# A change to a kernel

A Trainium2 kernel in raw Bass. Each change is traced through the code before it is run; then its result is given, and at the end why.

## The inputs

From the reference program:

~~~python
D_MODEL = 1024
BATCH = 1
SEQ = 256
DEPTH = 2
HEAD_DIM = 64
A_HEADS = 8
B_HEADS = 4
C_HEADS = 4
A_WIDTH = A_HEADS * HEAD_DIM
B_WIDTH = B_HEADS * HEAD_DIM
C_WIDTH = C_HEADS * HEAD_DIM
MIX_WIDTH = A_WIDTH + B_WIDTH + C_WIDTH
MOBA_BLOCK = 256
MOBA_TOPK = 3
MOBA_QCHUNK = 128
RET_CHUNK = 256
MLSTM_CHUNK = 128
PAD_MULT = 256
CONV_K = 4
RMS_EPS = 1e-6
HEAD_NORM_EPS = 1e-5
ROPE_BASE = 10000.0
SPLIT_SIZES = [A_WIDTH] * 4 + [B_WIDTH] * 4 + [C_WIDTH] * 5 + [C_HEADS, C_HEADS]
N_IN = sum(SPLIT_SIZES)
DEPTH_2 = 1
GRID_W = 64
D_MIX = D_MODEL
N_Q_HEADS = 8
N_KV_HEADS = 2
GQA_GROUP = N_Q_HEADS // N_KV_HEADS
ATTN_W = N_Q_HEADS * HEAD_DIM
KV_W = N_KV_HEADS * HEAD_DIM
LRU_W = D_MIX - ATTN_W
LRU_BLOCKS = 8
LRU_BW = LRU_W // LRU_BLOCKS
LRU_C = 8.0
CONV_W = 4
CONV_PAD_L = 2
ROPE_THETA = 10000.0
ROPE_HALF = HEAD_DIM // 2
Q_BLOCK = 128
N_EXPERTS = 32
TOP_K = 4
D_FF = D_MODEL
SWIGLU_ALPHA = 1.702
SWIGLU_LIMIT = 7.0
MOE_BLOCK = 256
NORM_EPS = 1e-5
def setup_inputs(seed=0):
    out = dict(first_inputs(seed))
    for name, value in second_inputs(seed + 1).items():
        if name != "x":
            out[name + "_2"] = value
    return out
def setup_inputs(seed=0):
    import zlib
    import numpy as np
    out = dict(_drawn_inputs(seed))
    spreads = {}
    factors = {'b_gate_2': 8.0, 'b_up_2': 24.172, 'b_down_2': 8.0}
    for name, (base, spread) in spreads.items():
        noise = np.random.default_rng([zlib.crc32(name.encode()), seed]).standard_normal(out[name].shape)
        drawn = base * np.exp(spread * noise) if base else spread * noise
        out[name] = __import__('jax').numpy.asarray(drawn.astype(out[name].dtype))
    for name, factor in factors.items():
        out[name] = (out[name] * factor).astype(out[name].dtype)
    return out
~~~

## The kernel

This version passes the check below. Parts that the changes do not touch are left out, as marked.

~~~python
from contextlib import ExitStack
import numpy as np
import concourse.bass as bass
from concourse import mybir
F32 = mybir.dt.float32
I32 = mybir.dt.int32
U32 = mybir.dt.uint32
ALU = mybir.AluOpType
ACT = mybir.ActivationFunctionType
AX = mybir.AxisListType.X
P = 128
D = 1024
S = 256
TC = S // P
KC = D // P
HD = 64
DEPTH = 2
# ... lines 18 to 21 left out
E = 32
TOPK = 4
T = 32
# ... lines 25 to 36 left out
BLOCK2_TURNS = 6
GATE_UP_LOADS = [(w, h) for h in range(2) for w in ("w_gate_2", "w_up_2")]
DOWN_LOADS = [("w_down_2", h) for h in range(2)]
EXPERT_TURNS = len(GATE_UP_LOADS) + len(DOWN_LOADS)
TR_L, PJ_L, SC_L = 16, 18, 27
ARG_L, RES_L, POW_L = 8, 10, 4
# ... lines 43 to 48 stand in the diff
BIAS_ROUND = 4
MAX_BLOCKS = 64
PACK_DOWNS, PACK_COUNT = 64, 512
TABLE = MAX_BLOCKS + S // T
FIRST_EXPERTS = 2
N_ROWS1 = 28
# ... lines 55 to 71 left out
def shape_constants():
# ... lines 73 to 108 left out
    t["iota64"] = np.tile(np.arange(TABLE, dtype=f), (P, 1))
# ... lines 110 to 122 left out
def build(nc, ins, out):
    consts_at = ins["consts_at"]
    ctx = ExitStack()
    with ctx:
        def sb(name, shape, dt=F32):
            return ctx.enter_context(nc.sbuf_tensor(name, shape, dt))
        def sem(name):
            return ctx.enter_context(nc.semaphore(name))
        ring = sb("ring", [P, SLOTS + 2, SLOT])
# ... lines 132 to 136 left out
        const = sb("const", [P, ins["consts"].shape[1]])
        def K(name):
            a, n = consts_at[name]
            return const[:, a:a + n]
        ident, ones = K("ident"), K("ones")
        x_mem = sb("x_mem", [P, TC * D + 6 * CAUSAL + 8 * S + C_HEADS * CAUSAL])
        x_mem5, mem34 = x_mem[:, 0:TC * D + 6 * CAUSAL], x_mem[:, TC * D + 6 * CAUSAL:]
        x = x_mem5[:, 0:TC * D].rearrange("p (c d) -> p c d", c=TC)
        xn = sb("xn", [P, TC, D])
        hT = before(1, 0, (KC, S))
        yT = hT
        rows = sb("rows", [P, P])
        cols_all = sb("cols_all", [P, P])
        gb_all = sb("gb_all", [C_HEADS, DEPTH, 2])
        hw_all = before(1, 3072, (DEPTH, 2, 256))
        roww = sb("roww", [P, D])
        qkw = sb("qkw", [P, 2, HD])
        brout = sb("brout", [P, E])
        small = sb("small", [P, 256])
        wr = sb("wr", [P, KC, E])
        mem1 = sb("mem1", [P, 8 * S])
        mem2 = sb("mem2", [P, 4 * 260])
# ... lines 159 to 162 left out
        vC = sb("vC", [P, TC, C_HEADS, HD + 1])
        cg = sb("cg", [P, TC, 264])
# ... lines 165 to 199 left out
        ao = four(xn_flat[:, 4 * S:8 * S])
        sqL, sqA = gate[1][1], sq2
        neg2, sum2, half_b = small[:, 80:88], small[:, 88:96], small[:, 192:208]
        def score_banks(pair):
            return PJ[0:2] if pair == 1 else SC
        SCORES_ARG, ONE_MINUS_ARG = (5, 6, 8, 9), (7, 10)
# ... lines 206 to 212 stand in the diff
        hid_at = sb("hid_at", [P, MAX_BLOCKS], I32)
        at = [0]
        def piece(*shape):
            n = int(np.prod(shape))
# ... lines 217 to 224 stand in the diff
        of_expert = piece(TABLE)[0:2 * E, :]
        blocks_of, block_0, block_1, slot_0, mine = (piece(1)[0:2 * E, :] for _ in range(5))
        n_total = sb("n_total", [P, 1], I32)
        in_use = vC[:, :, :, :].rearrange("p c h d -> p (c h d)")
        quarter = [slice(T * q, T * (q + 1)) for q in range(Q)]
# ... lines 230 to 236 stand in the diff
        gates_down = const[2 * E:3 * E, free_at + D:free_at + D + S]
        xs_sb, xT, hT_sb, y_sb = (mem1[:, QD * i:QD * (i + 1)] for i in range(4))
        h_sb, g_sb = (mem1[0:2 * T, 512 * i:512 * (i + 1)] for i in (2, 3))
        hT_all = x_mem[:, SLOT:SLOT + HIDDEN * QD]
        u_sb, tanh_g = (const[0:2 * T, free_at + D + 512 * i:free_at + D + 512 * (i + 1)] for i in range(2))
        flat = lambda a: a[:, :, :].rearrange("p c n -> p (c n)")
        selg = flat(cg)[:, 0:TC * P].rearrange("p (c n) -> p c n", c=TC)
        gT = flat(cg)[:, TC * P:TC * P + S]
        sel = in_use[:, 0:TC * T].rearrange("p (c n) -> p c n", c=TC)
        bsel = in_use[0:2 * E, TC * T:TC * T + T]
        lower, spot_terms, key_row = (in_use[0:2 * E, 128 + E * i:128 + E * (i + 1)] for i in range(3))
        spread, at_spot, earlier = (in_use[0:E, 128 + E * i:128 + E * (i + 1)] for i in range(3, 6))
        over_of = in_use[0:2 * E, 128 + 6 * E:128 + 6 * E + S // T]
        key_col, rank, spot = (in_use[0:2 * E, 128 + 6 * E + S // T + i:129 + 6 * E + S // T + i] for i in range(3))
        weight_slot = [ring[:, n, :] for n in range(8)] + [x_mem5[:, 0:SLOT]]
        assert len(weight_slot) == RING
        bank = [ctx.enter_context(nc.psum_tensor(f"bank{i}", [P, 512], F32)) for i in range(8)]
        PJ, TR, SC = bank[0:4], bank[4:6], bank[6:8]
# ... lines 255 to 259 left out
        x_in, consts_in = [sem(f"x_in{c}") for c in range(TC)], sem("consts_in")
        rows_in = sem("rows_in")
        ident_in = sem("ident_in")
        params_in, roww_in = sem("params_in"), sem("roww_in")
        w_in_slot = [sem(f"w_in_slot{i}") for i in range(SLOTS + 2)]
        expert_in = [sem(f"expert_in{i}") for i in range(RING)]
        half_used, down_used = sem("half_used"), sem("down_used")
        banks_clear = sem("banks_clear")
        load_begun = sem("load_begun")
        x_ready, xh_ready, sq_ready = sem("x_ready"), sem("xh_ready"), sem("sq_ready")
        xn_ready = sem("xn_ready")
        xw_ready = sem("xw_ready")
        tr_ready, tr_used = sem("tr_ready"), sem("tr_used")
        pj_ready, pj_used = sem("pj_ready"), sem("pj_used")
        sc_ready, sc_used = sem("sc_ready"), sem("sc_used")
        out_ready = sem("out_ready")
        act_arg, act_res = sem("act_arg"), sem("act_res")
        pow_arg, pow_res = sem("pow_arg"), sem("pow_res")
        probs_ready = sem("probs_ready")
        decay_ready, decay_squared = sem("decay_ready"), sem("decay_squared")
        qkC_ready, rotB_ready = sem("qkC_ready"), sem("rotB_ready")
        yC_ready, yB_ready = sem("yC_ready"), sem("yB_ready")
        fills = sem("fills")
        dve_step = sem("dve_step")
        xc_ready, lru_w_in, lru_w_zero = sem("xc_ready"), sem("lru_w_in"), sem("lru_w_zero")
        qk_ready, lru_ready, y2_ready = sem("qk_ready"), sem("lru_ready"), sem("y2_ready")
        bias_in, bdown_in, wr_in = sem("bias_in"), sem("bdown_in"), sem("wr_in")
        mask_ready, gates_ready, count_ready = sem("mask_ready"), sem("gates_ready"), sem("count_ready")
        tables_ready, first_ready = sem("tables_ready"), sem("first_ready")
        x_used, bias_added, counts_0 = sem("x_used"), sem("bias_added"), sem("counts_0")
        spread_ready, at_spot_ready, earlier_ready = sem("spread_ready"), sem("at_spot_ready"), sem("earlier_ready")
# ... lines 291 to 296 stand in the diff
        class Steps:
            def __init__(self, eng, s, base=0):
                self.eng, self.s, self.base, self.n = eng, s, base, 0
            def go(self, i):
                i.then_inc(self.s, 1)
                self.n += 1
            def wait(self):
                self.eng.wait_ge(self.s, self.base + self.n)
            def do(self, i):
                self.go(i)
                self.wait()
# ... lines 308 to 331 left out
        def _(sp):
# ... lines 333 to 339 left out
            def slot_free(turn, l):
# ... lines 341 to 346 left out
                sp.sem_inc(load_begun, 1)
# ... lines 348 to 391 left out
            for n in range(RING):
                free_before_experts(n)
                sp.sem_inc(load_begun, 1)
                e, at = load_of(n)
                load_turn(slice(e, e + 1), at, n)
            def reload(one, first_n, turns):
                through, expert = {}, {}
                for n in range(first_n, first_n + turns):
                    e, at = load_of(n)
                    if e not in through:
                        through[e] = sp.value_load(n_through[0:1, one(e)], min_val=1, max_val=MAX_BLOCKS - 1)
# ... lines 403 to 410 left out
                    sp.sem_inc(load_begun, 1)
# ... lines 412 to 432 left out
        def _(pool):
# ... lines 434 to 467 left out
            pool.memset(y_sb, 0.0).then_inc(zeroed, 1)
            pool.memset(gT, 0.0).then_inc(zeroed, 1)
            pool.memset(h_sb, 0.0).then_inc(zeroed, 1)
# ... lines 471 to 478 left out
            blocks = pool.value_load(n_total[0:1, 0:1], min_val=E, max_val=MAX_BLOCKS - 1)
# ... lines 480 to 483 left out
        def _(act):
# ... lines 485 to 494 left out
            for l in range(DEPTH):
# ... lines 496 to 556 left out
                for c in range(2):
                    b = unit(12 + c)[:, :].rearrange("p (c s) -> p c s", c=2)
                    A(agT[:, 2 * c:2 * c + 2, :], b, ACT.Copy)
                    used(A(eg[:, 2 * c:2 * c + 2, :], b, ACT.Tanh, scale=0.5))
                softmax_exp(2)
                for c in range(2):
                    b = unit(14 + c)
                    used(A(rawB[:, 2 * c:2 * c + 2, :], b[:, :].rearrange("p (c s) -> p c s", c=2), ACT.Copy))
                softmax_exp(3)
                for c in range(TC):
                    b = unit(16 + c)
                    A(vgB[:, c, :], b[:, :], ACT.Copy)
# ... lines 569 to 598 left out
            for c in range(TC):
                b = unit2(c)
                A(qk[:, c, 8:10, :], b[:, 0:P].rearrange("p (g d) -> p g d", d=HD), ACT.Copy)
                used2(A(v2[:, c, :], b[:, P:2 * P], ACT.Copy))
            for c in range(2):
                b = unit2(2 + c)
                used2(A(lraw[:, 2 * c:2 * c + 2, 2:2 + S], b[:, :].rearrange("p (c s) -> p c s", c=2), ACT.Copy))
            for c in range(TC):
                b = unit2(4 + c)
                used2(A(qk[:, c, 0:8, :].rearrange("p (j g) d -> p g j d", g=2),
                        b[:, :].rearrange("p (g j d) -> p g j d", g=2, d=HD), ACT.Copy))
            for d in range(2):
                for g in range(2):
                    for h in range(2):
                        b = unit2(6 + 4 * d + 2 * g + h)
                        for j in range(2):
                            c = 2 * h + j
                            i = A(gate[d][g][:, c, :], b[:, S * j:S * (j + 1)], ACT.Tanh, scale=0.5,
                                  bias=half_b[:, 8 * g + 4 * d + c:8 * g + 4 * d + c + 1])
# ... lines 618 to 623 left out
            def exponentials(pair):
                act.wait_ge(act_arg, DEPTH * ARG_L + SCORES_ARG[pair])
                for j in range(2):
                    for c in range(TC):
                        n = 2 * j + c
                        i = A(p2[:, 2 * (pair % 2) + j, S * c:S * (c + 1)], score_banks(pair)[j][:, S * c:S * (c + 1)], ACT.Exp,
                              scale=SCALE, bias=neg2[:, 4 * (pair % 2) + n:4 * (pair % 2) + n + 1],
# ... lines 631 to 654 left out
            for q in range(Q):
                w2 = roww[quarter[q], :].rearrange("k (h p b c) -> k h b p c", h=2, b=2, c=2)[:, q // 2, q % 2, :, :]
                A(w2q[quarter[q], :].rearrange("k (p c) -> k p c", c=2), w2, ACT.Copy).then_inc(w2q_ready, 1)
            for c in range(TC):
# ... lines 659 to 661 left out
                if c == 0:
                    act.wait_ge(rows0_turned, 1)
                    A(hT[:, 0:4, 0:P], PJ[0][:, :].rearrange("p (k s) -> p k s", k=4), ACT.Copy).then_inc(hT0_ready, 1)
            A(expL[:, 0, 0:1], ones[:, 0:1], ACT.Exp).then_inc(exp_ready, 1)
            act.wait_ge(pow_res, DEPTH * POW_L + 5)
            for c in range(TC):
                i = A(xn[:, c, :], x[:, c, :], ACT.Copy, scale=small[:, 32 + c:33 + c])
            i.then_inc(xn_ready, 1)
            act.wait_ge(exp_ready, 1)
            arg2()
            for c in range(TC):
# ... lines 673 to 680 stand in the diff
                act.wait_ge(ex["ht"], j + 1)
                A(hT_all[:, bass.ds(at, QD)], src, ACT.Copy).then_inc(ex["ht_out"], 1)
            def gate_up(j):
                act.wait_ge(ex["g"], j + 1)
                act.wait_ge(ex["h"], j + 1)
                A(u_sb, UB[2 * T:4 * T, :], ACT.Copy).then_inc(ex["uc"], 1)
                act.wait_ge(ex["ht"], j + 1)
                A(xT, XTB, ACT.Copy).then_inc(ex["xt_out"], 1)
# ... lines 689 to 691 left out
            blocks = act.value_load(n_total[0:1, 0:1], min_val=E, max_val=MAX_BLOCKS - 1)
            with act.Fori(0, blocks) as j:
                gate_up(j)
            turned_hidden(blocks, LAST_HTB)
# ... lines 696 to 704 left out
            for h in range(2):
                part = slice(512 * h, 512 * (h + 1))
                i = A(xn[:, 0, part], xn[:, 0, part], ACT.Copy, scale=small[:, 32:33])
# ... lines 708 to 711 left out
        def _(pe):
# ... lines 713 to 732 left out
            pe.sem_inc(pj_ready, PJ_0)
            pe.sem_inc(out_ready, OUT_0)
# ... lines 735 to 737 left out
            tp(TR[1][:, 0:n], rows[0:n, :], ident[0:n, 0:n]).then_inc(tr_ready, 1)
            def turn_chunk(banks, c):
                for n in range(2):
# ... lines 741 to 743 left out
                    i.then_inc(tr_ready, 1)
            for l in range(DEPTH):
# ... lines 746 to 749 left out
                def tr(u):
                    pe.wait_ge(tr_used, l * TR_L + max(u, 1))
                    return TR[u % 2]
# ... lines 753 to 774 left out
                def a_turn(pair):
                    pe.wait_ge(probs_ready, l * 4 + (pair + 1))
                    for h in (2 * pair, 2 * pair + 1):
# ... lines 778 to 780 left out
                        i.then_inc(tr_ready, 1)
                def a_out(pair):
                    b = sc([14, 17, 24, 25][pair])
                    pe.wait_ge(tr_used, l * TR_L + [9, 11, 13, 16][pair])
# ... lines 785 to 793 left out
                pe.wait_ge(tr_used, l * TR_L + 3)
# ... lines 795 to 801 left out
                pe.wait_ge(tr_used, l * TR_L + 5)
# ... lines 803 to 810 left out
                i.then_inc(tr_ready, 1)
# ... lines 812 to 827 left out
                i.then_inc(tr_ready, 1)
# ... lines 829 to 888 left out
                i.then_inc(tr_ready, 1)
# ... lines 890 to 899 left out
                pe.wait_ge(tr_used, l * TR_L + 14)
# ... lines 901 to 921 left out
                i.then_inc(tr_ready, 1)
                if l == DEPTH - 1:
                    pe.wait_ge(params_in, 16 * N_PARAM_LOADS)
                    pe.wait_ge(tr_used, DEPTH * TR_L)
                    tp(TR[0][:, 0:N_ROWS], rows[0:N_ROWS, :], ident[0:N_ROWS, 0:N_ROWS]).then_inc(tr_ready, 1)
                out_rows(3, agT[:, 3, :])
                pe.wait_ge(tr_used, l * TR_L + 17)
# ... lines 929 to 935 left out
            def tr2(u=0):
                pe.wait_ge(tr_used, tr_n[0] - 1)
                tr_n[0] += 1
                return TR[tr_n[0] % 2]
# ... lines 940 to 953 left out
            pe.wait_ge(tr_used, tr_n[0])
# ... lines 955 to 961 left out
            pe.wait_ge(tr_used, tr_n[0])
# ... lines 963 to 987 left out
            for chunks in ((4,), (0, 1), (2, 3)):
# ... lines 989 to 992 left out
                i.then_inc(tr_ready, 1)
            pe.wait_ge(tr_used, tr_n[0])
# ... lines 995 to 997 left out
            def turn2(pair):
                pe.wait_ge(probs_ready, DEPTH * 4 + pair + 1)
                for j in range(2):
# ... lines 1001 to 1005 left out
                    i.then_inc(tr_ready, 1)
            def out2(pair):
                pe.wait_ge(tr_used, tr_n[0])
# ... lines 1009 to 1014 left out
                i.then_inc(tr_ready, 1)
            w = [slot_cols(4, 512), slot_cols(5, 512)]
            def attn_rows(ks, first, chunks=range(TC)):
                pe.wait_ge(y2_ready, 1 if first else 2)
# ... lines 1019 to 1057 left out
            square_sums(1, sqL).then_inc(tr_ready, 1)
            lru_rows(1)
            lru_rows(2)
            pe.wait_ge(tr_used, tr_n[0])
# ... lines 1062 to 1095 left out
            def biases():
                for q in range(Q):
                    of = slice(E * (q // 2), E * (q // 2 + 1))
                    i = mm(gate_up_bank(q), bsel[of, :], bias[of, 512 * (q % 2):512 * (q % 2 + 1)], start=True, stop=False,
                           skip_group_check=True)
                i.then_inc(ex["bias"], 1)
            def add_up(turn):
                for q in range(Q):
                    c = (q + turn) % 2
                    half = slice(QD * (q % 2), QD * (q % 2 + 1))
# ... lines 1106 to 1108 left out
            def turn_rows(c):
                pe.wait_ge(x_ready, 2 * DEPTH + 5 + c)
                for n in range(2):
                    if c:
                        b = tr2()
# ... lines 1114 to 1118 left out
                    i.then_inc(tr_ready if (c, n) != (0, 0) else rows0_turned, 1)
# ... lines 1120 to 1137 left out
            pe.wait_ge(tr_used, first_turned)
            route(0)
            pe.wait_ge(tr_used, tr_n[0])
# ... lines 1141 to 1148 left out
            pe.wait_ge(mask_ready, 1)
            before = K("tri")
            counts, totals = PJ[0], PJ[1]
            mm(counts[:, 0:E], before, mask[:, 0, :], start=True, stop=True)
            mm(counts[:, E:2 * E], ones, mask[:, 0, :], start=True, stop=False, skip_group_check=True)
            mm(counts[:, E:2 * E], before, mask[:, 1, :], start=False, stop=True, skip_group_check=True).then_inc(out_ready, 1)
            mm(totals[:, 0:E], ones, mask[:, 0, :], start=True, stop=False, skip_group_check=True)
            mm(totals[:, 0:E], ones, mask[:, 1, :], start=False, stop=True, skip_group_check=True)
            for m in range(2):
                for c in range(TC):
                    i = mm(totals[E * m:E * (m + 1), E:E + 1], mask[:, c, :], ones[:, 0:1], start=(c == 0),
# ... lines 1160 to 1165 left out
            b = tr2()
            for c in range(TC):
                i = tp(b[0:E, P * c:P * (c + 1)], gates[:, c, :], ident)
            i.then_inc(tr_ready, 1)
            pe.wait_ge(spread_ready, 1)
            b = tr2()
            mm(b[0:2 * E, 0:E], ones[0:E, 0:2 * E], spread, start=True, stop=True).then_inc(tr_ready, 1)
            pe.wait_ge(ex["xs_out"], 1)
            turn_tokens2(UB, xs_sb).then_inc(ex["xt"], 1)
            pe.wait_ge(first_ready, 1)
            pe.wait_ge(earlier_ready, 1)
            b = tr2()
            for m in range(2):
                i = mm(b[E * m:E * (m + 1), 0:1], earlier, blocks_of[0:E, :], start=True, stop=True, skip_group_check=True)
            i.then_inc(tr_ready, 1)
            b = tr2()
            for c in range(TC):
                tp(b[0:E, P * c:P * (c + 1)], place[:, c, :], ident)
            pe.wait_ge(at_spot_ready, 1)
            mm(b[0:1, S:S + E], blocks_of[0:E, :], at_spot, start=True, stop=True, skip_group_check=True)
            mm(b[0:1, S + E:S + 2 * E], K("expert_no")[0:E, :], at_spot, start=True, stop=True,
               skip_group_check=True).then_inc(tr_ready, 1)
            pe.wait_ge(bias_in, 32)
# ... lines 1189 to 1195 stand in the diff
                    o = TABLE * (2 * n + c)
                    i = mm(b[:, o:o + TABLE], src[:, P * c:P * (c + 1)], of_expert[0:E, :], start=True, stop=True,
# ... lines 1198 to 1206 stand in the diff
                return i
            def gate_up(downs, j, weights):
                pe.wait_ge(ex["xt_out"], j + 1)
                gate_up_product(weights(0), weights(1), 0, range(4)).then_inc(half_used, 1)
                pe.wait_ge(ex["sel"], j + 2)
                pe.wait_ge(ex["gt_out"], downs + 1)
# ... lines 1213 to 1223 left out
                pe.sem_inc(banks_clear, 1)
                biases()
            def down(last, j, weights):
# ... lines 1227 to 1233 left out
                pe.sem_inc(banks_clear, 1)
# ... lines 1235 to 1242 left out
            def table(t, one, low, high):
                return pe.value_load(t[0:1, one], min_val=low, max_val=high)
# ... lines 1245 to 1247 left out
            def gate_up_then_down(e, one, at, rounds):
# ... lines 1249 to 1251 left out
                count = (of_e >> 9) + 1
                weights = lambda t: arrived_load(4 + EXPERT_TURNS * at + t, rounds)
                first = before_e + downs
                with pe.Fori(0, count) as b:
                    gate_up(before_e, first + b, weights)
                with pe.Fori(0, downs) as b:
                    down(first + count, before_e + b, weights)
                return first, count
            static = lambda e: slice(e, e + 1)
            with pe.Fori(0, expert_0) as b:
# ... lines 1262 to 1270 left out
            pe.sem_inc(banks_clear, 1)
# ... lines 1272 to 1280 left out
            for at in range(rest):
                last, count = gate_up_then_down(rounds * RING_EXPERTS + at + 1, static, at, rounds)
            blocks = last + count
            pe.wait_ge(ex["bias"], blocks + 1)
            pe.wait_ge(ex["xt_out"], blocks + 1)
            pe.wait_ge(ex["ht_out"], blocks + 1)
            pe.wait_ge(ex["h"], blocks + 1)
            pe.sem_inc(banks_clear, 1)
            turn_hidden(LAST_HTB).then_inc(ex["ht"], 1)
            with pe.Fori(0, count) as b:
                down(blocks, last + b, lambda t: arrived_load(E * EXPERT_TURNS - EXPERT_TURNS + t))
            pe.wait_ge(ex["y_out"], blocks + 1)
            pe.wait_ge(ex["gt_out"], blocks + 1)
            add_up(0).then_inc(ex["sum"], 1)
            pe.wait_ge(ex["sum"], blocks + 1)
            add_up(1).then_inc(ex["out"], 1)
        @block.vector
        def _(v):
            tt, ts, stt = v.tensor_tensor, v.tensor_scalar, v.scalar_tensor_tensor
            def bc(a, n):
                return a.unsqueeze(2).to_broadcast([a.shape[0], a.shape[1], n])
            for c in range(TC):
                v.wait_ge(x_in[c], 16)
                v.sem_inc(x_ready, 1)
            st = Steps(v, dve_step)
            n_sq, n_pow, n_tr = [0], [0], [1]
# ... lines 1307 to 1310 left out
            def tr2():
                n_tr[0] += 1
                v.wait_ge(tr_ready, n_tr[0])
                return TR[n_tr[0] % 2]
            def tr2_done(i):
                i.then_inc(tr_used, 1)
            def mean_square(c):
                n_sq[0] += 1
                v.wait_ge(sq_ready, n_sq[0])
                stt(out=small[:, c:c + 1], in0=small[:, 64 + 2 * c:65 + 2 * c], scalar=RMS_EPS,
# ... lines 1321 to 1332 left out
            v.wait_ge(tr_ready, 1)
            v.tensor_copy(cols_all[:, 0:DEPTH * N_ROWS1], TR[1][:, 0:DEPTH * N_ROWS1]).then_inc(tr_used, 1)
# ... lines 1335 to 1337 left out
            v.wait_ge(tr_used, 1)
# ... lines 1339 to 1341 left out
            for l in range(DEPTH):
# ... lines 1343 to 1346 left out
                def tr(u):
                    v.wait_ge(tr_ready, l * TR_L + (u + 2))
                    return TR[u % 2]
                def tr_done(i):
                    i.then_inc(tr_used, 1)
# ... lines 1352 to 1379 left out
                v.wait_ge(tr_used, l * TR_L + 6)
# ... lines 1381 to 1387 left out
                for j in range(4):
# ... lines 1389 to 1399 left out
                    if j < 3:
                        st.wait()
# ... lines 1402 to 1420 left out
                v.wait_ge(tr_used, l * TR_L + 7)
# ... lines 1422 to 1433 left out
                blocks = wC.rearrange("p h (j n) -> p h j n", j=3)[:, :, 0:3:2, :]
# ... lines 1435 to 1443 left out
                def a_softmax(pair):
# ... lines 1445 to 1453 left out
                    st.wait()
# ... lines 1455 to 1481 left out
                st.wait()
# ... lines 1483 to 1563 left out
            def mean_squares(c):
# ... lines 1565 to 1570 left out
                stt(out=argw, in0=arg, scalar=NORM_EPS, in1=argw, op0=ALU.mult, op1=ALU.add).then_inc(pow_arg, 1)
# ... lines 1572 to 1583 left out
            v.wait_ge(tr_used, 2 + DEPTH * TR_L)
# ... lines 1585 to 1593 left out
            def result2():
                res.n += 1
                res.wait()
# ... lines 1597 to 1620 left out
            for j in range(4):
# ... lines 1622 to 1628 left out
                if j < 3:
                    st.wait()
            v.wait_ge(xc_ready, 1)
            for c in range(TC):
# ... lines 1633 to 1642 left out
                st.wait()
# ... lines 1644 to 1651 left out
                st.wait()
# ... lines 1653 to 1687 left out
            def weighted(src, key, chunks, first, ready):
                for n, c in enumerate(chunks):
                    i = ts(yT[:, first + c, :], src[:, c, :], col(key, c), None, ALU.mult)
                    i.then_inc(ready, 1) if n == len(chunks) - 1 else st.go(i)
            def maxima2(pair):
                neg = neg2[:, 4 * (pair % 2):4 * (pair % 2) + 4]
                v.wait_ge(sc_ready, DEPTH * SC_L + 2 * pair + 2)
                for j in range(2):
                    scores = score_banks(pair)[j][:, :].rearrange("p (c k) -> p c k", c=2)
                    st.go(v.tensor_reduce(neg[:, 2 * j:2 * j + 2], scores, AX, ALU.max))
                st.wait()
# ... lines 1699 to 1707 left out
            def turned2(pair):
                for j in range(2):
                    b = tr2()
                    tr2_done(v.tensor_copy(pT2[:, j, :], b[:, :]))
            def out2(pair):
                b = tr2()
                r, c = HD * (pair % 2), pair // 2
                tr2_done(v.tensor_copy(ao[r:r + HD, c:c + 3:2, :], b[r:r + HD, :].rearrange("p (j s) -> p j s", j=2)))
# ... lines 1716 to 1729 left out
            v.wait_ge(tr_used, n_tr[0])
# ... lines 1731 to 1742 left out
            b = tr2()
# ... lines 1744 to 1746 left out
            v.sem_inc(tr_used, 1)
# ... lines 1748 to 1752 left out
            st.wait()
# ... lines 1754 to 1757 left out
            b = tr2()
            powered(ts(small[:, 0:4], b[:, 0:4], 1.0 / LRU, NORM_EPS, ALU.mult, ALU.add))
            v.sem_inc(tr_used, 1)
            def add_rows(bank, n, at, last=False):
                c, part = n // 2, slice(512 * (n % 2), 512 * (n % 2 + 1))
                i = stt(out=x[:, c, part], in0=bank[:, :], scalar=small[:, at + c:at + c + 1], in1=x[:, c, part], op0=ALU.mult,
                        op1=ALU.add)
                i.then_inc(x_ready, 1) if last else st.go(i)
            for c in range(TC):
# ... lines 1767 to 1769 left out
                st.wait()
# ... lines 1771 to 1774 left out
            iota = K("slot_iota")
            by_chunk = lambda a: a.rearrange("q (p c) -> q c p", c=2)
            as_chunks = lambda a: a.rearrange("q (c p) -> q c p", c=2)
            def select(at0, at1, ready, of=K("slot_iota")[:, 0:T]):
                st2.go(ts(sel[:, 0, :], of, at0, None, ALU.is_equal))
                ts(sel[:, 1, :], of, at1, None, ALU.is_equal).then_inc(ready, 1)
            def turned_rows(c, n):
                b = tr2()
                if c == 0:
                    b = PJ[n]
                tr2_done(v.tensor_copy(hT[:, 4 * n:4 * n + 4, P * c:P * (c + 1)], b[:, :].rearrange("p (k s) -> p k s", k=4)))
# ... lines 1786 to 1790 left out
            v.tensor_reduce(stacked, ident.rearrange("p (q e) -> p e q", q=Q), AX, ALU.add).then_inc(stacked_ready, 1)
            tt(bsel[:, :], ident[0:2 * E, 0:1].to_broadcast([2 * E, T]), ident[0:2 * E, E:E + 1].to_broadcast([2 * E, T]),
               ALU.add).then_inc(ex["bsel"], 1)
            v.wait_ge(logitsT_ready, 1)
            v.tensor_copy(logitsT[:, 0:P], PJ[0][:, 0:P]).then_inc(logitsT_out, 1)
            st.go(tt(K("tri"), K("tri"), ident, ALU.subtract))
# ... lines 1797 to 1802 stand in the diff
            for c in range(TC):
                st.go(stt(out=logits[:, c, :], in0=PJ[0][:, 2 * P + E * c:2 * P + E * (c + 1)], scalar=small[:, 32 + c:33 + c],
                          in1=brout[:, :], op0=ALU.mult, op1=ALU.add))
            st.wait()
# ... lines 1807 to 1820 stand in the diff
            st.go(v.tensor_reduce(rsum, gates, AX, ALU.add))
            v.wait_ge(out_ready, OUT_0 + OUT_L * DEPTH + 8)
            st.do(stt(out=place, in0=PJ[0][:, 0:2 * E].rearrange("p (c e) -> p c e", c=2), scalar=1.0, in1=mask,
                      op0=ALU.add, op1=ALU.mult))
            st2 = st
            select(place[:, 0, 0:1], place[:, 1, 0:1], ex["sel"], of=K("iota64")[:, 1:T + 1])
            st.do(v.reciprocal(rsum, rsum))
            tt(gates, gates, bc(rsum, E), ALU.mult).then_inc(gates_ready, 1)
            v.wait_ge(out_ready, OUT_0 + OUT_L * DEPTH + 9)
            st.go(tt(key_row, PJ[1][0:2 * E, 0:E], K("key_row")[0:2 * E, :], ALU.add))
            st.go(tt(key_col, PJ[1][0:2 * E, E:E + 1], K("key_col")[0:2 * E, :], ALU.add))
            st.do(v.tensor_copy(mine, PJ[1][0:2 * E, E:E + 1]))
            st.go(ts(lower, key_row, key_col, None, ALU.is_lt))
            st.do(ts(over_of, K("filled")[0:2 * E, :], mine, None, ALU.is_lt))
# ... lines 1835 to 1840 stand in the diff
            st.do(v.tensor_reduce(spot, spot_terms, AX, ALU.add))
            ts(spread, ident[0:E, 0:E], spot[0:E, :], None, ALU.mult).then_inc(spread_ready, 1)
            ts(at_spot, blocks[0:E, 0:E], spot[0:E, :], None, ALU.is_equal).then_inc(at_spot_ready, 1)
# ... lines 1844 to 1851 stand in the diff
            v.sem_inc(tr_used, 1)
# ... lines 1853 to 1873 stand in the diff
            tables = b[:, 0:4 * TABLE].rearrange("p (n c j) -> p n c j", n=2, c=TC)
            st.do(stt(out=slot_at, in0=blocks.unsqueeze(1).to_broadcast([P, TC, TABLE]), scalar=-float(T),
                      in1=tables[:, 0, :, :], op0=ALU.mult, op1=ALU.add))
            tr2_done(ts(slot_gate, tables[:, 1, :, :], 0.5, None, ALU.mult))
            v.wait_ge(tr_used, n_tr[0])
            v.sem_inc(ex["gt_out"], 1)
            v.sem_inc(ex["y_out"], 1)
            v.sem_inc(ex["h"], 1)
# ... lines 1882 to 1885 left out
            st.go(ts(packed_high[:, 1:E], nblk[:, 1:E], float(PACK_COUNT), -float(PACK_COUNT + PACK_DOWNS), ALU.mult, ALU.add))
            st.do(stt(out=packed_low[:, 1:E], in0=nblk[:, 0:E - 1], scalar=float(PACK_DOWNS - 1), in1=ncum[:, 0:E - 1],
                      op0=ALU.mult, op1=ALU.add))
            tt(packed[:, 1:E], packed_high[:, 1:E], packed_low[:, 1:E], ALU.add).then_inc(count_ready, 1)
            st.go(v.tensor_copy(gates_down, gatesT))
            st.wait()
            v.wait_ge(count_ready, 5)
            for c in range(TC):
                ts(selg[:, c, :], iota, slot_at[:, c, 0:1], slot_gate[:, c, 0:1], ALU.is_equal, ALU.mult).then_inc(ex["selg"], 1)
# ... lines 1895 to 1897 left out
            def gate_up(j, step):
                st2 = Steps(v, dve_step, step)
                v.wait_ge(ex["xs"], j + 2)
                v.wait_ge(ex["bias"], j + 1)
                tt(as_chunks(xs_sb), by_chunk(XGB[:, 0:QD]), by_chunk(w2q), ALU.mult).then_inc(ex["xs_out"], 1)
                for c in range(TC):
                    i = ts(sel[:, c, :], iota[:, 0:T], slot_at[:, c, bass.ds(j + 2, 1)], None, ALU.is_equal)
                    i.then_inc(ex["sel"], 1) if c else st2.go(i)
                v.wait_ge(half_used, j + 1)
                of = of_expert[0:2 * E, bass.ds(j + 1, 1)].to_broadcast([2 * E, T])
# ... lines 1908 to 1913 left out
                st2.do(stt(out=u_sb, in0=u_sb, scalar=1.0, in1=g_sb, op0=ALU.add, op1=ALU.mult))
                v.wait_ge(ex["eg"], j + 1)
                v.wait_ge(ex["ht"], j + 1)
                stt(out=chunked(h_sb), in0=natural(tanh_g), scalar=1.0, in1=natural(u_sb), op0=ALU.add,
                    op1=ALU.mult).then_inc(ex["h"], 1)
                assert st2.n == A_STEPS, f"A_STEPS = {st2.n}"
            def down(j):
# ... lines 1921 to 1923 left out
                for c in range(TC):
                    i = ts(selg[:, c, :], iota, slot_at[:, c, bass.ds(j + 1, 1)], slot_gate[:, c, bass.ds(j + 1, 1)], ALU.is_equal,
                           ALU.mult)
                    i.then_inc(ex["selg"], 1)
                v.wait_ge(ex["y"], j + 2)
                v.tensor_copy(y_sb, YB[:, 0:QD]).then_inc(ex["y_out"], 1)
# ... lines 1930 to 1936 stand in the diff
                before_e = number(n_first, bass.ds(e - 1, 1), 0, MAX_BLOCKS - 2)
                downs = number(n_blocks, bass.ds(e - 1, 1), 1, S // T)
                first = number(n_first, bass.ds(e, 1), 0, MAX_BLOCKS - 2)
                count = number(n_blocks, bass.ds(e, 1), 1, S // T)
                with v.Fori(0, count) as b:
                    gate_up(first + b, first * A_STEPS + b * A_STEPS + st_main)
                with v.Fori(0, downs) as b:
                    down(before_e + b)
            first = number(n_first, slice(E - 1, E), 0, MAX_BLOCKS - 2)
            count = number(n_blocks, slice(E - 1, E), 1, S // T)
            with v.Fori(0, count) as b:
                down(first + b)
            v.wait_ge(roww_in, 48)
            v.wait_ge(ex["out"], 1)
            for n in (2, 3, 0, 1):
                if n == 0:
                    act_done(17)
                c, part = n // 2, slice(512 * (n % 2), 512 * (n % 2 + 1))
                tt(xn[:, c, part], OUT[n][:, :], roww[:, part], ALU.mult).then_inc(ex["weighted"], 1)
            act_done(19)
            powered(stt(out=small[:, 0:2], in0=small[:, 64:68:2], scalar=NORM_EPS, in1=small[:, 65:69:2], op0=ALU.add,
                        op1=ALU.add))
            v.wait_ge(ex["weighted"], 4)
            for h in range(2):
                part = slice(512 * h, 512 * (h + 1))
# ... lines 1962 to 1981 left out
~~~

## The check

Each version is built for the chip and then run in the instruction-level simulator with its race detector on. The run must end, and the outputs must be finite and agree with the reference within bounds. A version can fail by a data race, a semaphore race, a deadlock, NaN or inf, wrong values, a read of memory that it has not written, or a refusal by the build. The simulator fills memory that was never written with NaN and refuses most reads of bytes that still belong to an earlier tile.

## Change 1, to the kernel above

~~~diff
--- before.py
+++ after.py
@@ -43,6 +43,7 @@
 OUT_L = 4
 PJ_0, OUT_0 = 5, 2
 A_STEPS = 3
+UNUSED = -3.0e38
 HIDDEN = 2 * (S // T) - 1
 RING = 9
 RING_EXPERTS = 3
@@ -206,7 +207,7 @@
         EXP_RES, ROOT_RES, SQUARE_RES = (5, 6, 7, 8), (9, 10), (11, 12)
         def lam(i):
             return small[:, 136 + 8 * i:144 + 8 * i]
-        top_at = sb("top_at", [P, TC, 8], U32)
+        n_block0 = sb("n_block0", [1, 1], I32)
         n_blocks, n_first = sb("n_blocks", [P, E], I32), sb("n_first", [P, E], I32)
         n_through, packed = sb("n_through", [P, E], I32), sb("packed", [P, E], I32)
         expert_at = sb("expert_at", [P, E], I32)
@@ -217,8 +218,10 @@
             a = mem2[:, at[0]:at[0] + n]
             at[0] += n
             return a if len(shape) == 1 else a.rearrange("p (c n) -> p c n", c=shape[0])
-        logits, mask, expL, gates = (piece(TC, E) for _ in range(4))
-        top, top_atf, place = piece(TC, 8), piece(TC, 8), piece(TC, E)
+        logits_kept, logits_left = piece(TC, E + TOPK), piece(TC, E + TOPK)
+        logits = logits_kept[:, :, 0:E]
+        mask, expL, gates = (piece(TC, E) for _ in range(3))
+        top, place = piece(TC, 8), piece(TC, E)
         negL, rsum = piece(TC), piece(TC)
         nblk, ncum, packed_high, packed_low = (piece(E) for _ in range(4))
         slot_at, slot_gate = piece(TC, TABLE), piece(TC, TABLE)
@@ -230,7 +233,6 @@
         stacked = piece(E)
         w2q = const[:, free_at + 2 * D + S:free_at + 2 * D + 2 * S]
         logitsT = mem1[:, 6 * QD:7 * QD]
-        same = in_use[:, 128:128 + TC * TOPK * E].rearrange("p (c k e) -> p c k e", c=TC, k=TOPK)
         gatesT = mem4[0:E, D:D + S]
         placeT = mem4[0:E, D + S:D + 2 * S]
         bias, bdown = const[0:2 * E, free_at:free_at + D], const[2 * E:3 * E, free_at:free_at + D]
@@ -291,6 +293,7 @@
         rows0_turned, hT0_ready, w2q_ready, stacked_ready = (sem(n) for n in ("rows0_turned", "hT0_ready", "w2q_ready", "stacked_ready"))
         logitsT_ready, logitsT_out, exp_ready, zeroed = (sem(n) for n in ("logitsT_ready", "logitsT_out", "exp_ready", "zeroed"))
         out_done = sem("out_done")
+        gatesT_ready, slot0_ready, placeT_ready = sem("gatesT_ready"), sem("slot0_ready"), sem("placeT_ready")
         ex = {n: sem("ex_" + n) for n in
               ("sel", "xs", "xs_out", "xt", "xt_out", "g", "uc", "gc", "eg", "h", "ht", "ht_out", "hs", "y", "y_out", "sum", "added",
                "selg", "gt", "gt_out", "bsel", "bias", "out", "weighted")}
@@ -673,8 +676,14 @@
                 i = A(expL[:, c, :], logits[:, c, :], ACT.Exp, bias=negL[:, c:c + 1])
             i.then_inc(act_res, 1)
             act.sem_inc(ex["ht_out"], 1)
+            turns = DEPTH * TR_L + 26
+            act.wait_ge(tr_ready, turns)
+            A(gatesT, TR[turns % 2][0:E, 0:S], ACT.Copy).then_inc(gatesT_ready, 1)
             act.wait_ge(ex["xt"], 1)
             A(xT, UB[:, 0:QD], ACT.Copy).then_inc(ex["xt_out"], 1)
+            act.wait_ge(slot0_ready, 1)
+            act.wait_ge(tr_ready, turns + 3)
+            A(placeT, TR[(turns + 3) % 2][0:E, 0:S], ACT.Identity, bias=slot_0[0:E, :]).then_inc(placeT_ready, 1)
             act.wait_ge(count_ready, 5)
             def turned_hidden(j, src=HTB):
                 at = act.value_load(hid_at[0:1, bass.ds(j, 1)], min_val=0, max_val=(HIDDEN - 1) * QD)
@@ -1189,7 +1198,11 @@
             pe.wait_ge(ex["xt_out"], 1)
             pe.wait_ge(ex["bsel"], 1)
             biases()
+            pe.wait_ge(counts_0, 1)
+            expert_0 = pe.value_load(n_block0[0:1, 0:1], min_val=1, max_val=S // T)
+            pe.wait_ge(zeroed, 3)
             pe.wait_ge(tables_ready, 1)
+            pe.wait_ge(placeT_ready, 1)
             b = tr2()
             for n, src in enumerate((placeT, gatesT)):
                 for c in range(TC):
@@ -1198,9 +1211,6 @@
                            skip_group_check=True)
             i.then_inc(tr_ready, 1)
             pe.sem_inc(ex["y"], 1)
-            pe.wait_ge(counts_0, 1)
-            expert_0 = pe.value_load(n_blocks[0:1, 0:1], min_val=1, max_val=S // T)
-            pe.wait_ge(zeroed, 3)
             def turn_hidden(dst=HTB):
                 for c in range(4):
                     i = tp(dst[:, 2 * T * c:2 * T * (c + 1)], h_sb[:, P * c:P * (c + 1)], ident[0:2 * T, 0:2 * T])
@@ -1797,6 +1807,7 @@
             v.wait_ge(logitsT_ready, 2)
             v.tensor_copy(logitsT[:, P:2 * P], PJ[1][:, 0:P]).then_inc(logitsT_out, 1)
             v.tensor_copy(hid_at[:, :], K("hid_at")).then_inc(count_ready, 1)
+            st.go(v.memset(logits_kept[:, :, E:E + TOPK], UNUSED))
             n_pow[0] += 1
             v.wait_ge(pow_res, n_pow[0])
             v.wait_ge(out_ready, OUT_0 + OUT_L * DEPTH + 7)
@@ -1807,14 +1818,13 @@
             for c in range(TC):
                 st.go(v.max(out=top[:, c, :], in_=logits[:, c, :]))
             st.wait()
+            st.go(v.memset(top[:, :, TOPK:8], UNUSED))
             arg2(ts(negL.unsqueeze(2), top[:, :, 0:1], -1.0, None, ALU.mult))
-            for c in range(TC):
-                st.go(v.max_index(top_at[:, c, :], top[:, c, :], logits[:, c, :]))
             st.wait()
-            st.do(v.tensor_copy(top_atf, top_at[:, :, :]))
-            st.do(tt(same, K("iota64")[:, 0:E].unsqueeze(1).unsqueeze(1).to_broadcast([P, TC, TOPK, E]),
-                     top_atf[:, :, 0:TOPK].unsqueeze(3).to_broadcast([P, TC, TOPK, E]), ALU.is_equal))
-            v.tensor_reduce(mask, same.rearrange("p c k e -> p c e k"), AX, ALU.add).then_inc(mask_ready, 1)
+            for c in range(TC):
+                st.go(v.match_replace(logits_left[:, c, :], top[:, c, :], logits_kept[:, c, :], UNUSED))
+            st.wait()
+            tt(mask, logits, logits_left[:, :, 0:E], ALU.not_equal).then_inc(mask_ready, 1)
             act_done(15)
             v.wait_ge(mask_ready, 1)
             st.do(tt(gates, expL, mask, ALU.mult))
@@ -1835,6 +1845,8 @@
             st.go(v.tensor_reduce(rank, lower, AX, ALU.add))
             v.tensor_reduce(blocks_of, over_of, AX, ALU.add).then_inc(first_ready, 1)
             st.wait()
+            v.wait_ge(first_ready, 1)
+            v.tensor_copy(n_block0[0:1, :], blocks_of[0:1, :]).then_inc(counts_0, 1)
             blocks = K("iota64")
             st.do(stt(out=spot_terms, in0=blocks[0:2 * E, 0:E], scalar=rank, in1=K("spot_of_rank")[0:2 * E, :], op0=ALU.is_equal,
                       op1=ALU.mult))
@@ -1844,8 +1856,9 @@
             v.wait_ge(w2q_ready, 4)
             v.wait_ge(ex["xs"], 1)
             tt(as_chunks(xs_sb), by_chunk(GB[:, 0:QD]), by_chunk(w2q), ALU.mult).then_inc(ex["xs_out"], 1)
-            b = tr2()
-            tr2_done(v.tensor_copy(gatesT, b[0:E, 0:S]))
+            n_tr[0] += 1
+            v.wait_ge(gatesT_ready, 1)
+            v.sem_inc(tr_used, 1)
             b = tr2()
             ts(earlier, b[0:E, 0:E], spot[0:E, :], None, ALU.is_gt).then_inc(earlier_ready, 1)
             v.wait_ge(earlier_ready, 1)
@@ -1853,21 +1866,22 @@
             v.wait_ge(first_ready, 1)
             b = tr2()
             first = b[0:2 * E, 0:1]
+            ts(slot_0, first, float(T), -1.0, ALU.mult, ALU.add).then_inc(slot0_ready, 1)
             st.go(v.tensor_copy(block_0, first))
             st.go(tt(block_1, blocks_of, first, ALU.add))
-            tr2_done(ts(slot_0, first, float(T), -1.0, ALU.mult, ALU.add))
             st.wait()
-            v.wait_ge(tr_used, n_tr[0])
-            st.go(ts(of_expert, blocks[0:2 * E, :], block_0, None, ALU.is_ge))
+            v.wait_ge(slot0_ready, 1)
+            v.sem_inc(tr_used, 1)
+            st.do(ts(of_expert, blocks[0:2 * E, :], block_0, None, ALU.is_ge))
+            stt(out=of_expert, in0=blocks[0:2 * E, :], scalar=block_1, in1=of_expert, op0=ALU.is_lt, op1=ALU.mult).then_inc(tables_ready, 1)
             b = tr2()
-            st.do(ts(placeT, b[0:E, 0:S], slot_0[0:E, :], None, ALU.add))
-            stt(out=of_expert, in0=blocks[0:2 * E, :], scalar=block_1, in1=of_expert, op0=ALU.is_lt, op1=ALU.mult).then_inc(tables_ready, 1)
+            v.wait_ge(placeT_ready, 1)
             v.tensor_copy(n_blocks[0:1, :], b[0:1, S:S + E]).then_inc(counts_0, 1)
             v.tensor_copy(expert_at[0:1, :], b[0:1, S + E:S + 2 * E]).then_inc(count_ready, 1)
             st.go(v.tensor_copy(nblk[0:1, :], b[0:1, S:S + E]))
             st.wait()
             v.wait_ge(count_ready, 2)
-            v.wait_ge(counts_0, 1)
+            v.wait_ge(counts_0, 2)
             v.sem_inc(tr_used, 1)
             st.go(v.tensor_tensor_scan(ncum[0:1, :], ones[0:1, 0:E], nblk[0:1, :], 0.0, ALU.mult, ALU.add))
             b = tr2()
@@ -1930,7 +1944,7 @@
             def number(t, one, low, high):
                 return v.value_load(t[0:1, one], min_val=low, max_val=high)
             v.wait_ge(counts_0, 1)
-            count = number(n_blocks, slice(0, 1), 1, S // T)
+            count = number(n_block0, slice(0, 1), 1, S // T)
             with v.Fori(0, count) as b:
                 gate_up(b, b * A_STEPS + st_main)
             with v.Fori(1, E) as e:
~~~

### Trace

1. The diff, hunk by hunk.
   - Adds UNUSED = -3.0e38.
   - `top_at` goes; `n_block0` [1,1] I32 comes.
   - In mem2, `logits` becomes a view of `logits_kept` [P,2,36]; `logits_left` is added and `top_atf` goes.
   - `same` goes.
   - Three semaphores are added.
   - ACT copies gatesT and placeT out of the TR banks.
   - PE reads `n_block0` earlier and waits on `zeroed` and `placeT_ready` before the table products.
   - DVE fills pads, then uses `match_replace` and `not_equal` for the mask.
   - `n_block0` is copied from `blocks_of`, so `counts_0` now reaches 2.
   - The gatesT, slot_0 and placeT steps are rearranged.
   - The first DVE loop count comes from `n_block0`.

2. Space in mem2 (1040 floats), with TABLE = 64+8 = 72. kept and left 144, mask/expL/gates 192 (336), top 16 (352), place 64 (416), negL and rsum 4 (420), four of 32 (548), slot_at and slot_gate 288 (836), of_expert 72 (908), five singles (913), stacked 32 (945). The end moves from 881 to 945 and fits. Could floats 881 to 944 hold other live data? Every `piece` line prints. `stacked` is written on DVE after the block's last `add_rows`, which consumed the attention and LRU products; older mem2 views sit in left-out lines. Nothing printed reads such a view this late.

3. Mask. The pads [32:36] are written by `st.go(v.memset(...))`. The logits follow with `st.go`, and `st.wait()` covers both before `v.max` and `match_replace`. `v.max` fills top[0:8] from 32 logits; after `st.wait()`, top[4:8] becomes UNUSED, disjoint from the `top[:, :, 0:1]` that `arg2` reads, and another `st.wait()` precedes `match_replace`. Each row then searches 8 values in 36: four real ones, and four UNUSED that find the four pads. Only the four real positions change. On a tie, does one value mark two places? The eight searches are for eight slots, and two equal values in top are meant to take two occurrences, the case `max_index` also had; the Trainium skill does not state the tie rule. `logits != left` gives 1.0 at four experts. -3e38 is finite in fp32 and no logit equals it. Both inputs are SBUF from partition 0, so the Vector quadrant hang described by the Trainium skill's VectorE page is not possible here.

4. `logits_left` is written under `st.go` for c = 0 and 1, then `st.wait()`, then `tt(mask...)`. Pads of left are written by `match_replace` and never read. ACT's exponentials read `logits` while DVE only reads it. Closed.

5. Numbering of turns. `turns` = 2*16+26 = 58. Is the gates turn number 58? PE starts with turn 1, the layers add 32 to give 33, and the parameter turn is 34 (`v.wait_ge(tr_used, 2 + DEPTH * TR_L)`). Then come 3 chunk turns, 8 from turn2, 4 from out2, 1 for the sums and 3 row turns (the first increments rows0_turned): 19, reaching 53. The one or more turns in lines 940 to 961 are left out; four of them would make gates 58, and two `tr_used` waits there fit with several. The deciding lines are left out. Relative positions print: gates n, spread n+1, earlier n+2, place n+3, matching `turns + 3`.

6. The rows count deserves a correction: DVE's `turned_rows` calls `tr2()` for each of its calls, and for c = 0, n = 0 ACT does the copy, so three DVE turns agree with three PE increments. The count of 53 stands.

7. gatesT: PE increments tr_ready to 58, ACT reads TR[0] and increments `gatesT_ready`; DVE advances n_tr, waits on it, and increments tr_used to 58. Turn 60 reuses TR[0] and `tr2` needs tr_used 58, so ACT's read has ended. Could DVE's `sem_inc` overtake the completion of turn 57? PE had `pe.wait_ge(tr_used, tr_n[0])` before the second routing product, whose logitsT_ready DVE has since waited for. It closes.

8. Turn 60: DVE reads `first` three times; `st.wait()` and `slot0_ready` precede `v.sem_inc(tr_used, 1)`. The removed `tr_used` wait covered slot_0, and slot0_ready takes its place. block_0 and block_1 are complete before `of_expert`.

9. Turn 61 in TR[1]: PE writes the transposed place and the two rows at S, then increments. ACT waits for slot0_ready and tr_ready 61, and writes placeT with Identity and bias slot_0: place + 32*first - 1, as the old add. DVE waits for `placeT_ready` before it reads the same bank and quadrant, so the PSUM page's collision of two engines cannot occur. tr_used rises only after counts_0 2, count_ready 2 and st.

10. Readers of placeT and gatesT: PE waits for placeT_ready, and gatesT is covered because turn 62 needs tr_used 60, past DVE's gatesT_ready wait. DVE's `gates_down` copy follows the same wait. `of_expert` is guarded by tables_ready.

11. Deadlock? ACT blocks at 58 before xT. PE reaches 58 after gates_ready, which needs the ACT exponentials already issued, and needs no xt_out before it. PE then sends spread and xt, and takes turn 60 without ACT's placeT. DVE produces slot0_ready from turn 60, PE's turn 61 needs tr_used 59 and `at_spot_ready`, ACT then finishes placeT, and both waiters proceed. PE's early `zeroed` wait needs three Pool memsets whose own waits are left out; nothing printed ties them to turn 62.

12. `n_block0`: does partition 0 equal the block count at spot 0? The old value was the sum of blocks_of over spots, so expert 0 must always have spot 0. SP issues the first nine loads with static `slice(e, e + 1)`, and the PE first loop uses four of them, so expert 0 is fixed first, as FIRST_EXPERTS = 2 indicates. blocks_of is complete under `first_ready`, and the copy converts a small integer. counts_0 reaches 1 with it, so PE and DVE reads are ordered. n_blocks arrives at 2, which DVE awaits.

13. No printed line fails. The riskiest new access is ACT's read of TR by the fixed number 58; the DVE handshake on gatesT_ready and placeT_ready closes its bank reuse, while the number itself rests partly on left-out turns. The forecast is a pass.

Verdict before the run: it passes the check (chance of passing: 82 in 100).

### Result

The version passed the check.

## Why change 1 passed

A near version failed with a data race:

~~~text
RaceCondition: Single-core race (core 0)
READ(mem2) without proper synchronization with prior op WRITE(mem2) which is DVE instruction #512, but this READ is only synchronized with DVE instructions through #511.
Prior Instruction I-5094 : DVE TensorReduce out=[dt.float32@mem2_set+908:[[1040, 64], [1, 1]]] in=[dt.float32@vC_set+320:[[520, 64], [1, 8]]] op=AluOpType.add axis=AxisListType.X  update:S[first_ready]++1
Current Instruction I-5096 : DVE TensorCopy wait:S[dve_step]>=304 out=[dt.int32@n_block0_set:[[1, 1], [1, 1]]] in=[dt.float32@mem2_set+908:[[1040, 1], [1, 1]]]  update:S[counts_0]++1
~~~

From that version to this one:

~~~diff
--- before.py
+++ after.py
@@ -1846,4 +1846,5 @@
             v.tensor_reduce(blocks_of, over_of, AX, ALU.add).then_inc(first_ready, 1)
             st.wait()
+            v.wait_ge(first_ready, 1)
             v.tensor_copy(n_block0[0:1, :], blocks_of[0:1, :]).then_inc(counts_0, 1)
             blocks = K("iota64")
~~~

The easiest place to break was the new `v.tensor_copy(n_block0[0:1, :], blocks_of[0:1, :])`. Its source is written by `v.tensor_reduce(blocks_of, over_of, AX, ALU.add).then_inc(first_ready, 1)`, which does not go through `st.go`. The `st.wait()` between them therefore covers `rank` and earlier steps but not `blocks_of`. The added `v.wait_ge(first_ready, 1)` waits for the reduce itself.

The near version lacks only that line. Its message shows TensorReduce I-5094 writing `mem2_set+908`, the offset of `blocks_of`, and updating `first_ready`. TensorCopy I-5096 reads the same offset behind `S[dve_step]>=304` alone, so it is ordered only through DVE instruction #511, while the write is #512.

The deciding rule is that a wait on one semaphore does not cover a write that signals only another and is issued after the instructions the wait counts. The code and the message both show it. The Trainium skill's VectorE page adds that the DRAIN does not make a same-engine read-after-write safe. In the kernel before the change, the printed DVE readers of `blocks_of` came after the later `v.wait_ge(first_ready, 1)`; the new copy stands ahead of that one.

The ACT reads of TR hold through `gatesT_ready` and `placeT_ready`, which DVE awaits before it raises `tr_used`. No chip run is shown.

The trace in hindsight. The forecast was right. Step 12 closed the risk the near version exposes, but briefly: "blocks_of is complete under `first_ready`". It did not say that the `st.wait()` in front leaves the reduce uncovered, and step 13 named ACT's TR read as riskiest instead. The sums recount: `blocks_of` at 908, as the message has it, the end at 945, and 34 + 19 = 53. One phrase in step 12 is wrong: the old value was not a sum "over spots" but the product of `blocks_of` with `at_spot`, a sum over experts that keeps the one whose spot is 0. Its conclusion, that expert 0 must have spot 0, is unaffected. Step 5 rested on left-out turns for 58, step 2 on older mem2 views, step 11 on Pool's waits, and step 12 on the unprinted spot table for expert 0. The pass settles for the simulator that these do not fail, and likewise the tie question in step 3 for these inputs.

To carry over. When a new read is placed soon after a same-engine write, check which semaphore that write increments: a step counter's wait does not cover a producer that signals a different semaphore and is issued after the last step the wait counts.
